# A change to a kernel

A Trainium2 kernel in Tile. Each change is traced through the code before it is run; then its result is given, and at the end why.

## The inputs

From the reference program:

~~~python
D_MODEL = 1024
BATCH = 1
SEQ = 512
DEPTH = 1
CTX_LEN = 256
GRID_W = 64
CHUNK = 128
RET_HEADS = 4
RET_DK = 256
RET_DV = 256
RET_W = RET_HEADS * RET_DK
ML_HEADS = 4
ML_DK = 256
ML_DV = 256
ML_W = ML_HEADS * ML_DK
CONV_W = 3
N_ML_GATES = 4 * ML_HEADS
N_GROUPS = 4
EXP_PER_GROUP = 8
N_EXPERTS = N_GROUPS * EXP_PER_GROUP
TOP_K = 2
D_EXPERT = 512
MOE_BLOCK = 128
DN_ALPHA = (2 * DEPTH) ** 0.25
DN_BETA = (8 * DEPTH) ** -0.25
ROPE_BASE = 10000.0
LN_EPS = 1e-5
NEG_INF = -1e30
IN_SIZES = [RET_W, RET_W, RET_W, RET_W, ML_W, ML_W, ML_W, ML_W, N_ML_GATES, D_MODEL, D_MODEL]
IN_COLS = int(sum(IN_SIZES))
IN_SPLITS = np.cumsum(IN_SIZES)[:-1].tolist()
kernel_name = "hybrid_retention_mlstm_hmoe_dit"
F32 = jnp.float32
_first_inputs = setup_inputs
_narrow_inputs = setup_inputs
~~~

The reference program's inputs, by name, type and shape:

~~~text
x: float32 [1, 512, 1024]
c: float32 [1, 1024]
ctx: float32 [1, 256, 1024]
c_ctx: float32 [1024]
w_ada: float32 [1, 1024, 6144]
b_ada: float32 [1, 6144]
w_in: float32 [1, 1024, 10256]
b_mgate: float32 [1, 16]
ml_conv_w: float32 [1, 3, 2048]
ml_conv_b: float32 [1, 2048]
ret_decay_logit: float32 [1, 2, 4]
w_ret_branch: float32 [1, 1024, 1024]
w_ml_branch: float32 [1, 1024, 1024]
w_out: float32 [1, 1024, 1024]
ln1_g: float32 [1, 1024]
ln1_b: float32 [1, 1024]
w_rg: float32 [1, 1024, 4]
b_rg: float32 [1, 4]
w_re: float32 [1, 1024, 32]
b_re: float32 [1, 32]
w_e1: float32 [1, 32, 1024, 512]
w_e3: float32 [1, 32, 1024, 512]
w_e2: float32 [1, 32, 512, 1024]
ln2_g: float32 [1, 1024]
ln2_b: float32 [1, 1024]
~~~

## The kernel

This version passes the check below. Parts that the changes do not touch are left out, as marked.

~~~python
from contextlib import ExitStack
import numpy as np
import concourse.bass as bass
import concourse.tile as tile
from concourse import mybir
from concourse.expressions import smin
F32 = mybir.dt.float32
F32R = mybir.dt.float32r
BF = mybir.dt.bfloat16
I32 = mybir.dt.int32
AF = mybir.ActivationFunctionType
OP = mybir.AluOpType
AX = mybir.AxisListType
PSUM = bass.MemoryType.PSUM
DRAM = bass.MemoryType.DRAM
P = 128
D = 1024
T = 512
# ... lines 19 to 21 left out
NE = 32
FE = 512
RING = (2, 6, 3)
NC = 112
YB = 2
# ... lines 27 to 47 left out
        np.eye(P, dtype=f),
# ... lines 49 to 58 left out
def build(tc, I, out, dbg=None):
    nc = tc.nc
    V, S, G, PE, SP = nc.vector, nc.scalar, nc.gpsimd, nc.tensor, nc.sync
    ES = ExitStack
    def dump(name, t):
        if dbg is not None and name in dbg:
# ... lines 65 to 69 left out
    dram = root.enter_context(tc.tile_pool(name="dram", bufs=1, space=DRAM))
# ... lines 71 to 74 left out
    y_d = dram.tile([NE * 64 + 1536, D], F32, name="y_d")
    u_d = dram.tile([4 * T, 256], F32, name="u_d")
    inv_d = dram.tile([32 * NC, 1], I32, name="inv_d")
# ... lines 78 to 87 left out
        V.tensor_scalar(b, v.bitcast(I32), 1, None, op0=OP.logical_shift_right)
# ... lines 89 to 107 left out
        S.activation(e, e, AF.Exp, scale=-1.0)
        z = new("z")
        V.tensor_scalar(z, e, 2.0, None, op0=OP.add)
# ... lines 111 to 117 left out
        V.scalar_tensor_tensor(w, w, 1.0, z, op0=OP.add, op1=OP.mult)
        V.tensor_scalar(z, x, 0.0, None, op0=OP.min)
# ... lines 120 to 144 left out
    def y_fill():
        plain = modp.tile([P, P], F32, name="plain")
        V.tensor_scalar(plain, aT[:, 0, 0:1].to_broadcast([P, P]), 0.0, 0.0, op0=OP.min, op1=OP.max)
        SP.dma_start(inv_d.rearrange("(s c) o -> s (c o)", c=NC), plain[0:32, 0:NC].bitcast(I32))
        for a in range(28):
            SP.dma_start(y_d[P * a:P * a + P, :].rearrange("p (a f) -> p a f", f=P),
                         plain.rearrange("p (o f) -> p o f", o=1).to_broadcast([P, NK, P]))
# ... lines 152 to 219 left out
    SP.dma_start(lg0, I["ret_decay_logit"][0].rearrange("(o a) b -> o (a b)", o=1).to_broadcast([P, 8]))
# ... lines 221 to 263 left out
    def modulated(v, js):
        dst, lo, hi = ((u_lat, 256, 768), (u_ctx, 0, 256))[v]
        rest = []
        for j in js:
# ... lines 268 to 271 left out
            if len(rest) > 1:
                rest.pop(0)()
        rest.pop()()
    first = [[pac.tile([P, T], F32, tag="acc", name="ps_q") for b in range(2)] for a in range(2)]
    EN = mybir.EngineType
    with tc.manual_schedule(engines={EN.PE, EN.DVE, EN.Activation}):
        pc = sps.tile([P, 512], F32, tag="pt", name="pc")[:, 0:16]
        PE.transpose(pc, crow, ident[0:16, 0:16])
        S.activation(csg, pc, AF.Tanh, scale=0.5)
        V.scalar_tensor_tensor(csg, csg, 1.0, pc, op0=OP.add, op1=OP.mult)
        V.tensor_scalar(cs, csg, 0.5, None, op0=OP.mult)
        for v in range(2):
            V.tensor_copy(cst.rearrange("p j (r v) -> p v j r", v=2)[:, v],
                          cs[:, 8 * v:8 * v + 8].rearrange("p (j o) -> p j o", o=1).to_broadcast([P, NK, 16]))
# ... lines 286 to 312 left out
    V.tensor_copy(lg, log_sigmoid(sp0, lg0, [P, 8], tag="lgs"))
# ... lines 314 to 392 left out
    G.memset(f32(v[0][:, :, 256:257]), 1.0)
    G.memset(f32(v[0][:, :, 257:258]), 0.0)
    G.memset(f32(v[1][:, :, 256:258]), 0.0)
# ... lines 396 to 398 left out
    def values(name, h):
        w = wcol(name, h)
        for pair in range(3):
            yield
            ps = pj.tile([P, 2, 256], F32, tag="pj", name="ps_v")
            for s in range(2):
                if pair == 0:
                    tok(ps[:, s, :], w, u_ctx, s)
                else:
                    tok(ps[:, s, :], w, u_lat, 2 * pair - 2 + s)
            split(v, ps, lambda a: a[:, 2 * pair:2 * pair + 2, 0:256])
    def gate_tok(name, h, dst, silu):
        w = wcol(name, h)
        for pair in range(2):
            yield
            ps = pj.tile([P, 2, 256], F32, tag="pj", name="ps_g")
            for s in range(2):
                yield
                tok(ps[:, s, :], w, u_lat, 2 * pair + s)
            d = dst[:, 2 * pair:2 * pair + 2, :]
# ... lines 419 to 456 left out
    def flush(pool=None):
        while late:
            late.pop(0)(pool)
# ... lines 460 to 473 left out
    def mod_rows():
        mw = mrs.enter_context(tc.tile_pool(name="mw", bufs=2, side="right"))
        for n in range(4):
            acc = mw.tile([P, D], F32, tag="macc", name="macc", bufs=1)
            G.memset(acc, 0.0)
            SP.dma_start(acc[0:1, :], I["b_ada"][0:1, (n + 2) * D:(n + 3) * D])
            for j in range(NK):
# ... lines 481 to 483 left out
                G.tensor_add(acc, acc, w)
# ... lines 485 to 493 left out
    r2 = rt_s.enter_context(tc.tile_pool(name="r2", bufs=2, reuse_waits="tile"))
# ... lines 495 to 500 left out
    def decay(h):
# ... lines 502 to 506 left out
        G.tensor_mul(e[:, 0:896], e[:, 0:896], t)
        S.activation(e[:, 896:], dpos[:, 512:1152], AF.Exp, scale=f)
        S.activation(t[:, 0:640], dneg[:, 0:640], AF.Exp, scale=b)
        G.tensor_add(e[:, 896:], e[:, 896:], t[:, 0:640])
        return e
    def rotate(dst, off, w, pss=()):
# ... lines 513 to 518 left out
        t1 = r2.tile([P, 2, T], F32, tag="rt1", name="rt1", bufs=1)
        t2 = r2.tile([P, 2, T], F32, tag="rt2", name="rt2", bufs=1)
        V.tensor_mul(t1[:, 0, :], pss[0], trig[:, 0, :])
        V.tensor_mul(t1[:, 1, :], pss[0], trig[:, 1, :])
        V.tensor_mul(t2[:, 0, :], pss[1], trig[:, 1, :])
        V.tensor_mul(t2[:, 1, :], pss[1], trig[:, 0, :])
        V.tensor_sub(t1[:, 0, :], t1[:, 0, :], t2[:, 0, :])
        V.tensor_add(t1[:, 1, :], t1[:, 1, :], t2[:, 1, :])
        split(dst, t1, lambda a: a[:, :, off:off + T])
# ... lines 528 to 538 left out
    def ret_att(h, dec, gate):
# ... lines 540 to 557 left out
        for n, (qh, kt) in enumerate(units):
# ... lines 559 to 565 left out
            hl = pend.pop(n)
# ... lines 567 to 574 left out
    for h in range(H):
# ... lines 576 to 585 left out
        nxt = ready.pop()
# ... lines 587 to 604 left out
        S.activation(y, ps, AF.Identity, bias=cw[:, f, 3:4], scale=cw[:, f, 1:2])
# ... lines 606 to 608 left out
        S.activation(t, y, AF.Tanh, scale=(1.0 if f < 8 else 16.0))
        V.scalar_tensor_tensor(y, t, 1.0, y, op0=OP.add, op1=OP.mult)
# ... lines 611 to 629 left out
    def neg_rows(h):
        nm = m2.tile([P, 2, T], F32, tag="nm", name="nm", bufs=1)
        for d in range(2):
            r = 4 * d + h
            ps = pj.tile([P, T], F32, tag="pj", name="ps_n")
            PE.matmul(ps, ident[0:8, r:r + 1].to_broadcast([8, P]), neg[d], start=True, stop=True)
            S.activation(nm[:, d, :], ps, AF.Copy)
        return nm
    def ml_att(h, nm, gate):
# ... lines 639 to 651 left out
        def front(n):
# ... lines 653 to 655 left out
            for d in range(2):
# ... lines 657 to 661 left out
                col = aT[:, kt, 4 * d + h:4 * d + h + 1]
                nmv = nm[:, d, qh * 256 + lo:qh * 256 + hi]
                wt = m2.tile([P, 256], F32, tag=f"w{d}", name=f"w{d}")
                if dg is None:
                    S.activation(wt[:, lo:hi], nmv, AF.Exp, bias=col)
                else:
                    po = 256 * d + (128 if (d == 1 and dg == 0) else 0)
                    V.scalar_tensor_tensor(wt[:, lo:hi], nmv, col, pen[:, po:po + hi - lo], op0=OP.add, op1=OP.min)
# ... lines 670 to 680 left out
        for n, (qh, kt) in enumerate(units):
# ... lines 682 to 688 left out
            res = pend.pop(n)
# ... lines 690 to 726 left out
    for h in range(H):
# ... lines 728 to 750 left out
        nxt = ready.pop()
# ... lines 752 to 795 left out
    def w_out(n):
# ... lines 797 to 800 left out
        SP.dma_start(g1, mod_d[0, c].rearrange("(o d) -> o d", o=1).to_broadcast([P, 256]))
        S.activation(g1, g1, AF.Copy, scale=0.5)
        G.tensor_mul(raw, raw, g1.rearrange("p (o f) -> p o f", o=1).to_broadcast([P, NK, 256]))
# ... lines 804 to 810 left out
    moec = root.enter_context(tc.tile_pool(name="moec", bufs=1))
    slots = []
# ... lines 813 to 837 left out
    gps = root.enter_context(tc.tile_pool(name="gps", bufs=1, space=PSUM))
# ... lines 839 to 843 left out
    def rows(pool, name, src):
        t = pool.tile([P, D], F32, name=name)
        SP.dma_start(t, src.rearrange("(o d) -> o d", o=1).to_broadcast([P, D]))
        return t
    l1g = rows(xp, "l1g", I["ln1_g"][0])
    l1b = rows(xp, "l1b", I["ln1_b"][0])
    xrs = [xp.tile([P, D], F32, name=f"xr{i}") for i in range(4)]
# ... lines 851 to 854 left out
    SP.dma_start(rb[:, 0:4], I["b_rg"][0:1, :].to_broadcast([P, 4]))
    SP.dma_start(rb[:, 4:36], I["b_re"][0:1, :].to_broadcast([P, 32]))
# ... lines 857 to 877 left out
    owni = moec.tile([P, 5], I32, name="owni")
    V.tensor_copy(owni, own)
    def permuted(name, src):
        t = p2.tile([P, D], F32, tag="up", name="rw")
        SP.dma_start(t, src.rearrange("(o d) -> o d", o=1).to_broadcast([P, D]))
# ... lines 883 to 887 left out
    V.tensor_scalar(sc2, sc2, 1.0, None, op0=OP.add)
    def rsqrt1(var, eps):
        v = p2.tile([P, 1], F32, tag="rnv", name="rs_v")
        V.tensor_scalar(v, var, eps, None, op0=OP.add)
# ... lines 892 to 911 left out
        live = dict(enumerate(gens))
# ... lines 913 to 932 left out
    def each(a, js):
        return fr[:, a, js].rearrange("p (j o) -> p j o", o=1).to_broadcast([P, 4, 36])
    pc = pr.tile([P, 144], F32, tag="ps_l", name="ps_c")
    for hf in range(2):
        js = slice(4 * hf, 4 * hf + 4)
        R = p2.tile([P, D], F32, tag="up", name="R")[:, 0:576].rearrange("p (j a e) -> p j a e", j=4, a=4)
        G.tensor_mul(R[:, :, 3, :], wr[:, js, :], each(2, js))
        G.tensor_mul(R[:, :, 2, :], wr[:, js, :], each(3, js))
        G.tensor_mul(R[:, :, 0, :], R[:, :, 2, :], each(1, js))
        G.tensor_mul(wr[:, js, :], R[:, :, 2, :], each(0, js))
# ... lines 943 to 949 left out
    def over(a, t, n):
        return a.rearrange("p (t o) -> p t o", o=1).to_broadcast([P, t, n])
    def first_max(src, nt, n, tag):
        m = p2.tile([P, 2], F32, tag="m" + tag, name="m")[:, 0:nt]
        V.reduce_max(m, src, axis=AX.X)
# ... lines 955 to 960 left out
        V.reduce_max(mx, c, axis=AX.X)
        yield
        return m, c, mx
    def route(i, nt, lt):
# ... lines 965 to 972 left out
        V.tensor_add(le.rearrange("p t (g e) -> p t g e", g=4), lt[:, :, 4:36].rearrange("p t (g e) -> p t g e", g=4),
                     out_[:, 0:nt].rearrange("p t (g o) -> p t g o", o=1).to_broadcast([P, nt, 4, 8]))
# ... lines 975 to 991 left out
        def ranked():
# ... lines 993 to 995 left out
            V.tensor_mul(rr, Ef, ps.rearrange("p t (o e) -> p t o e", o=1).to_broadcast([P, nt, 2, NE]))
# ... lines 997 to 1021 left out
    def affine(z, st, dst, gain, bias, by=lambda a: a):
        mv, rs = st
        V.scalar_tensor_tensor(by(dst), z, mv[:, 0:1], by(gain), op0=OP.subtract, op1=OP.mult)
        V.scalar_tensor_tensor(dst, dst, rs, bias, op0=OP.mult, op1=OP.add)
    def affine_a(z, st, dst, gain, bias, by=lambda a: a, eng=G):
# ... lines 1027 to 1029 left out
        S.activation(by(dst), z, AF.Identity, bias=nb, scale=rs)
        G.tensor_mul(dst, dst, gain)
        eng.tensor_add(dst, dst, bias)
    def one_hot(sg, i, e, GN):
        V.tensor_tensor(sg, iota[:, 0:64].rearrange("p (o s) -> p o s", o=1).to_broadcast([P, GN, 64]),
                        rm[:, i, e:e + GN].rearrange("p (e o) -> p e o", o=1).to_broadcast([P, GN, 64]), op=OP.is_equal)
# ... lines 1036 to 1041 left out
    def product(i, c, ks):
        if ks[0] == 0:
            pso[i, c] = gps.tile([P, 512], F32, tag=f"g{2 * i % 4 + c}", name="ps_o")
# ... lines 1045 to 1078 left out
        V.scalar_tensor_tensor(z, z, rs, l1b, op0=OP.mult, op1=OP.add)
# ... lines 1080 to 1113 left out
    with tc.manual_schedule(engines={EN.PE, EN.DVE, EN.Activation, EN.Pool}):
# ... lines 1115 to 1144 left out
        part_1(0, G)
# ... lines 1146 to 1150 left out
        part_2(0, G)
# ... lines 1152 to 1161 left out
        (cnt0, rank0, wts0), _ = run(route01, last_half(2))
        product(3, 1, range(3))
        turn(2)
        product(3, 1, range(3, 5))
        row_logits(2, 0)
        part_1(1, G)
        norm1(2)
        product(3, 1, range(5, 7))
        row_logits(2, 1)
        keep(2)
        cnt0()
        part_2(1, G)
        product(3, 1, range(7, 8))
        run(rank0())
        def logits(i, dst):
            yield from logits_a(i)
            yield
            while i not in TWO:
                yield
            yield from logits_b(i, dst)
        run(residual(3, 1))
        turn(3)
        row_logits(3, 0)
        row_logits(3, 1)
        run(first_norm(3), second(2), logits(2, lt2[:, 0, :]), wts0())
        new_up(2)
        norm2(2, affine_a)
        part_1(2, G)
        xg = [gps.tile([P, 2, 4, 64], F32, tag=f"g{a}", name="xg") for a in range(4)]
        for b in range(2):
            one_hot(sg0[:, b], b, 0, 4)
        gather_of(xg, sg0[:, 0], 0)
        def last_norm():
            yield from norm1_steps(3)
            yield from second(3)
            yield from logits_a(3)
            yield
            yield from logits_b(3, lt3[:, 0, :])
        (cnt2, rank2, wts2), *_ = run(route(2, 1, lt2), last_norm())
        cnt2()
        gather_of(xg, sg0[:, 1], 1)
        part_2(2, G)
        keep(3)
        new_up(3)
        lo, hi = slice(0, 5), slice(5, 8)
        norm2(3, affine_a, hi)
        norm2(3, affine, lo)
        run(rank2())
        one_hot(sg0[:, 2], 2, 0, 4)
        gather_of(xg, sg0[:, 2], 2)
        part_1(3, V, lo)
        (cnt3, rank3, wts3), = run(route(3, 1, lt3))
        cnt3()
        part_2(3, V, lo)
        part_1(3, G, hi)
        part_2(3, G, hi)
        run(rank3())
        one_hot(sg0[:, 3], 3, 0, 4)
        gather_of(xg, sg0[:, 3], 3)
        run(wts2(), wts3())
    cp = pr.tile([P, 512], F32, tag="ps_t", name="ps_c", bufs=2)[:, 0:NE]
    for b in range(4):
        PE.matmul(cp, ones, Eb[:, b, :], start=(b == 0), stop=(b == 3))
    cnt = moec.tile([P, NE], I32, name="cnt")
    V.tensor_copy(cnt, cp)
    nblk = moec.tile([P, NE], I32, name="nblk")
    V.tensor_scalar(nblk, cnt, 31, None, op0=OP.add)
    V.tensor_scalar(nblk, nblk, 5, None, op0=OP.logical_shift_right)
    wp.close()
    rights.close()
    ring_slots(RING[1], "right", root)
    po.close()
    mo = ES()
    ring_slots(RING[2], "left", mo)
    mr = mo.enter_context(tc.tile_pool(name="mr", bufs=2, side="right", reuse_waits="tile"))
    mb = mo.enter_context(tc.tile_pool(name="mb", bufs=2, reuse_waits="tile"))
    m1p = mo.enter_context(tc.tile_pool(name="m1p", bufs=1, reuse_waits="tile"))
    hps = mo.enter_context(tc.tile_pool(name="hps", bufs=2, space=PSUM))
    tps = mo.enter_context(tc.tile_pool(name="tps", bufs=1, space=PSUM))
    yps = mo.enter_context(tc.tile_pool(name="yps", bufs=1, space=PSUM))
# ... lines 1242 to 1248 stand in the diff
            V.tensor_copy(xT[:, :, a, :], xg[a][:, :, n, 32 * b:32 * b + 32])
        return xT
    def fetch(at, tag, bufs):
        xr = mr.tile([P, 256], F32, tag=tag, name="xr", bufs=bufs)
        G.indirect_dma_start(out=xr, out_offset=None, in_=u_d, in_offset=bass.IndirectOffsetOnAxis(ap=at, axis=0),
                             bounds_check=4 * T - 1, oob_is_err=False)
        return xr
    def facing(xr, b, pool, tag):
        pt = pool.tile([P, 512], F32, tag=tag, name="ps_x")[:, 0:256].rearrange("p (c q) -> p c q", c=2)
        for c in range(2):
            PE.transpose(pt[:, c, :], xr[:, c * P:(c + 1) * P], ident)
        xT = slots_of(b)
        V.tensor_copy(xT.rearrange("p c a s -> p c (a s)"), pt)
        return xT
    def stored(o):
        for q_ in scat:
            tc.declare_no_dep(o.ins, q_.ins, reason="each slot has its own rows")
        scat.append(o)
    def gated(tag):
        return mr.tile([64, 256], F32, tag=tag, name=tag, bufs=1)
    def swiglu(ps, t):
        S.activation(t, ps[0:64, 0:256], AF.Tanh, scale=0.5)
        V.scalar_tensor_tensor(t, t, 1.0, ps[0:64, 0:256], op0=OP.add, op1=OP.mult)
        V.scalar_tensor_tensor(t, t, 0.5, ps[64:128, 0:256], op0=OP.mult, op1=OP.mult)
        return t
    def turned(h):
        pt = tps.tile([P, 512], F32, tag="tp", name="ps_ht")[:, 0:P].rearrange("p (c s) -> p c s", c=2)
        for c in range(2):
            PE.transpose(pt[:, c, :], h[:, c * P:(c + 1) * P], ident[0:64, 0:64])
        hT = mb.tile([P, 2, 64], F32, tag="hT", name="hT", bufs=4)
        S.activation(hT, pt, AF.Copy)
        return hT
    def hidden_q(x, w, t):
        ps = hps.tile([P, 512], F32, tag="ph", name="ps_h")
        for kt in range(NK):
            for a in range(4):
                PE.matmul(ps[32 * a:32 * a + 32, 0:256], x[:, kt % 2, kt // 2, :],
                          w[a // 2][:, kt, 256 * (a % 2):256 * (a % 2) + 256],
                          start=(kt == 0), stop=(kt == NK - 1))
        return swiglu(ps, t)
    def output_q(h, w2, yq):
        hT = turned(h)
        py = yps.tile([P, 512], F32, tag="py", name="ps_y")
        for kt in range(4):
            for a in range(4):
                PE.matmul(py[32 * a:32 * a + 32, 0:256], hT[:, kt % 2, 32 * (kt // 2):32 * (kt // 2) + 32],
                          w2[:, kt, 256 * a:256 * a + 256], start=(kt == 0), stop=(kt == 3))
# ... lines 1296 to 1319 stand in the diff
        load(n)
    for b in range(4):
# ... lines 1322 to 1328 stand in the diff
        nil = m1p.tile([P, NE], F32, tag="nil", name="nil")
        V.memset(nil, 0.0)
        V.tensor_tensor_scan(obase, ov, nil, 0.0, op0=OP.add, op1=OP.add)
        V.tensor_sub(obase, obase, ov)
        V.tensor_scalar(ocol, obase, 2.0 * NE, None, op0=OP.add)
        V.tensor_scalar(obase, obase, 32.0, 64.0 * NE, op0=OP.mult, op1=OP.add)
        sel = m1p.tile([P, 3, 8], F32, name="sel")
        rr = mr.tile([P, 8, NE], F32, tag="yq", name="rr", bufs=1)
        E8 = Ea.rearrange("p i k e -> p (i k) e")
        for a, src in enumerate((eoff, obase)):
            V.tensor_mul(rr, E8, src.rearrange("p (o e) -> p o e", o=1).to_broadcast([P, 8, NE]))
            V.reduce_sum(sel[:, a, :], rr, axis=AX.X)
        r8 = rank.rearrange("p i k -> p (i k)")
        V.scalar_tensor_tensor(sel[:, 1, :], sel[:, 1, :], -64.0, sel[:, 0, :], op0=OP.add, op1=OP.subtract)
        V.tensor_scalar(sel[:, 2, :], r8, 63.5, None, op0=OP.is_gt)
        V.tensor_mul(sel[:, 1, :], sel[:, 1, :], sel[:, 2, :])
        V.tensor_add(sel[:, 0, :], sel[:, 0, :], sel[:, 1, :])
        V.tensor_add(yrow.rearrange("p i k -> p (i k)"), sel[:, 0, :], r8)
        rb8 = m1p.tile([P, 8], I32, name="rb8")
        V.tensor_copy(rb8, r8)
        V.tensor_scalar(rb8, rb8, 5, None, op0=OP.logical_shift_right)
        V.tensor_scalar(sel[:, 0, :], sel[:, 0, :], 1.0 / 32, None, op0=OP.mult)
        V.scalar_tensor_tensor(sel[:, 0, :], r8, float(NC), sel[:, 0, :], op0=OP.mult, op1=OP.add)
        pos = m1p.tile([P, 8], I32, name="pos")
        V.scalar_tensor_tensor(pos, rb8, 1.0 - 32 * NC, sel[:, 0, :], op0=OP.mult, op1=OP.add)
    tok = []
    for n in range(8):
        q_ = G.indirect_dma_start(out=inv_d, out_offset=bass.IndirectOffsetOnAxis(ap=pos[:, n:n + 1], axis=0),
                                  in_=owni[:, n // 2:n // 2 + 1], in_offset=None, bounds_check=32 * NC - 1, oob_is_err=False)
        for o in tok:
            tc.declare_no_dep(q_.ins, o.ins, reason="each assignment has its own slot")
        tok.append(q_)
# ... lines 1361 to 1368 stand in the diff
            n = nb
            if e + 1 < NE:
                nb = nc.values_load(nblk[0:1, e + 1:e + 2], min_val=0, max_val=16)
            yt = mr.tile([P, 512], F32, tag="yt", name="yt", bufs=YB)
# ... lines 1373 to 1391 stand in the diff
            for m in range(3):
                load(3 * e + m + sum(RING))
    issue.close()
    def slot(n, name):
        pool, tag = slots[n % sum(RING)]
        return pool.tile([P, 4, D], F32, tag=tag, name=name)
    x1 = slot(96, "x1")
    SP.dma_start(x1, x1_d.rearrange("(i p) d -> p i d", p=P))
    l2 = slot(97, "l2")
    for a, name in enumerate(("ln2_g", "ln2_b")):
        SP.dma_start(l2[:, a, :], I[name][0:1, :].to_broadcast([P, D]))
    ys = [slot(98 + k, "ys") for k in range(2)]
    p2 = mb
    dg = l2[:, 2, :].rearrange("p (a q) -> p a q", q=P)
    for i in range(4):
        for k in range(2):
            V.tensor_scalar(dg[:, 2 * i + k, :], ident, wk[:, i, k:k + 1], None, op0=OP.mult)
    for i in range(4):
        for k in range(2):
            G.indirect_dma_start(out=ys[k][:, i, :], out_offset=None, in_=y_d,
                                 in_offset=bass.IndirectOffsetOnAxis(ap=yrow[:, i, k:k + 1], axis=0),
                                 bounds_check=64 * NE + 1535, oob_is_err=False)
    zs = []
    for i in range(4):
        banks = ((gps, "g0"), (gps, "g1")), ((gps, "g2"), (gps, "g3")), ((hps, "ph"), (hps, "ph")), ((yps, "py"), (tps, "tp"))
        zs.append([pool.tile([P, 512], F32, tag=tag, name="ps_z") for pool, tag in banks[i]])
        for c, ps in enumerate(zs[i]):
            PE.matmul(ps, ident, x1[:, i, 512 * c:512 * c + 512], start=True, stop=False)
    def total(i):
        for k in range(2 if i else 1):
            for c, ps in enumerate(zs[i]):
                PE.matmul(ps, dg[:, 2 * i + k, :], ys[k][:, i, 512 * c:512 * c + 512], start=False, stop=(k == 1 or i == 0))
        if i == 0:
            for c, ps in enumerate(zs[i]):
                h = slice(512 * c, 512 * c + 512)
                V.scalar_tensor_tensor(x1[:, i, h], ys[1][:, i, h], wk[:, i, 1:2], ps, op0=OP.mult, op1=OP.add)
            zs[i] = [x1[:, i, 0:512], x1[:, i, 512:1024]]
        bn = p2.tile([P, 2, 6], F32, tag="bn", name="bn")
        for c, ps in enumerate(zs[i]):
            V.bn_stats(bn[:, c, :], ps)
            yield
        mv, rs = yield from aggregate(bn, EPS / ALPHA ** 2)
        if i == 3:
            for c, ps in enumerate(zs[i]):
                h = slice(512 * c, 512 * c + 512)
                V.scalar_tensor_tensor(x1[:, i, h], ps, mv[:, 0:1], l2[:, 0, h], op0=OP.subtract, op1=OP.mult)
            for c in range(2):
                h = slice(512 * c, 512 * c + 512)
                V.scalar_tensor_tensor(x1[:, i, h], x1[:, i, h], rs, l2[:, 1, h], op0=OP.mult, op1=OP.add)
                SP.dma_start(out[i * P:(i + 1) * P, h], x1[:, i, h])
            return
        nb = p2.tile([P, 1], F32, tag="nb", name="nb")
        V.scalar_tensor_tensor(nb, mv[:, 0:1], -1.0, rs, op0=OP.mult, op1=OP.mult)
        for c, ps in enumerate(zs[i]):
            S.activation(x1[:, i, 512 * c:512 * c + 512], ps, AF.Identity, bias=nb, scale=rs)
    def finish_row(i):
        for c in range(2):
            h = slice(512 * c, 512 * c + 512)
            z = x1[:, i, h]
            V.tensor_mul(z, z, l2[:, 0, h])
            yield
            G.tensor_add(z, z, l2[:, 1, h])
            SP.dma_start(out[i * P:(i + 1) * P, h], z)
    for i in range(4):
        run(total(i))
        if i in (1, 2):
            run(finish_row(i - 1))
    run(finish_row(2))
    mo.close()
    root.close()
_INS = ["x", "c", "ctx", "c_ctx", "w_ada", "b_ada", "w_in", "b_mgate", "ml_conv_w", "ml_conv_b", "ret_decay_logit",
        "w_ret_branch", "w_ml_branch", "w_out", "ln1_g", "ln1_b", "w_rg", "b_rg", "w_re", "b_re",
        "w_e1", "w_e3", "w_e2", "ln2_g", "ln2_b"]
def kernel(**inputs):
    import concourse.bacc as bacc
    from concourse.bass_utils import run_bass_kernel_spmd
    nc = bacc.Bacc("TRN2", target_bir_lowering=False, num_devices=1)
    arrays, aps = {}, {}
    for name, a in [(n, inputs[n]) for n in _INS] + list(constants().items()):
        a = np.ascontiguousarray(a)
# ... lines 1472 to 1478 left out
~~~

## The check

Each version is built for the chip and then run in the instruction-level simulator with its race detector on. The run must end, and the outputs must be finite and agree with the reference within bounds. A version can fail by a data race, a semaphore race, a deadlock, NaN or inf, wrong values, a read of memory that it has not written, or a refusal by the build. The simulator fills memory that was never written with NaN and refuses most reads of bytes that still belong to an earlier tile. Tile gives a tile its slot at its first write; tiles of one tag take their slots in the order in which the code first writes them, while other ready work may be reordered; a deadlock over slots is found when the kernel is built.

## Change 1, to the kernel above

~~~diff
--- before.py
+++ after.py
@@ -1242,7 +1242,7 @@
     g2q = m1p.tile([P, 256], F32, name="g2q")
     scat = []
     def slots_of(b):
-        return mb.tile([P, 2, 4, 32], F32, tag=f"xT{b}", name="xT", bufs=1 if b else 2)
+        return mb.tile([P, 2, 4, 32], F32, tag=f"xT{b}", name="xT", bufs=1 if b == 2 else 2)
     def slots_in(n, b):
         xT = slots_of(b)
         for a in range(4):
@@ -1296,24 +1296,27 @@
         V.tensor_mul(yq, py[:, 0:256], g2q)
     def several(e, w, n, yq):
         base = nc.values_load(ocol[0:1, e:e + 1], min_val=2 * NE, max_val=2 * NE + 32)
-        def some(col):
+        def rows(col, tag="xr2"):
             ix = mr.tile([P, 1], I32, tag="ix", name="ix", bufs=2)
             G.tensor_copy(ix, inv[:, bass.ds(col, 1)])
-            x = facing(fetch(ix, "xr2", 2), 2, tps, "tp")
-            output_q(hidden_q(x, w, gated("t")), w[2], yq)
+            return fetch(ix, tag, 2)
+        def some(col, xr):
+            output_q(hidden_q(facing(xr, 2, tps, "tp"), w, gated("t")), w[2], yq)
             for a in range(4):
-                stored(G.dma_start(y_d[bass.ds(col * 32, 32), 256 * a:256 * a + 256], yq[32 * a:32 * a + 32, :]))
+                stored(S.dma_start(y_d[bass.ds(col * 32, 32), 256 * a:256 * a + 256], yq[32 * a:32 * a + 32, :]))
         tc.mark_branch_hint_location(f"more{e}d", smin(n >> 2, 1), engines={EN.PE})
-        some(base)
+        xa, xb = rows(base), rows(base + 1)
+        some(base, xa)
         with tc.If(n > 3, label=f"more{e}d"):
-            some(base + 1)
+            some(base + 1, xb)
             with tc.If(n > 4):
-                some(base + 2)
+                xa, xb = rows(base + 2, "xr3"), rows(base + 3, "xr3")
+                some(base + 2, xa)
                 with tc.If(n > 5):
-                    some(base + 3)
+                    some(base + 3, xb)
                     with tc.If(n > 6):
                         with tc.For_i(6, n) as i:
-                            some(base + i - 2)
+                            some(base + i - 2, rows(base + i - 2))
     issue = ES()
     issue.enter_context(tc.manual_schedule(engines={EN.SP}))
     for n in range(RING[0], sum(RING)):
@@ -1322,7 +1325,7 @@
         SP.dma_start(g2q[32 * b:32 * b + 32, :], mod_d[3, 256 * b:256 * b + 256].rearrange("(o d) -> o d", o=1).to_broadcast([32, 256]))
     nb = nc.values_load(nblk[0:1, 0:1], min_val=0, max_val=16)
     with tc.manual_schedule(engines={EN.DVE}):
-        xnext = slots_in(0, 0)
+        xnext = [slots_in(0, b) for b in range(2)]
         ov = m1p.tile([P, NE], F32, tag="ov", name="ov")
         V.tensor_scalar(ov, nblk, -2.0, 0.0, op0=OP.add, op1=OP.max)
         V.scalar_tensor_tensor(ov, ov, 0.5, ov, op0=OP.is_gt, op1=OP.add)
@@ -1361,8 +1364,10 @@
     inv = m1p.tile([P, NC], I32, name="inv")
     for a in range(4):
         G.dma_start(inv[32 * a:32 * a + 32, :], inv_d.rearrange("(s c) o -> s (c o)", c=NC))
-    V.tensor_tensor(inv, inv, owni[:, 4:5].to_broadcast([P, NC]), op=OP.add)
-    xr = {e: fetch(inv[:, 2 * e:2 * e + 1], "xr", 2) for e in (4, 5)}
+    G.tensor_tensor(inv, inv, owni[:, 4:5].to_broadcast([P, NC]), op=OP.add)
+    def fetch_both(e):
+        return [fetch(inv[:, 2 * e + b:2 * e + b + 1], f"xr{b}", 2) for b in range(2)]
+    xr = {e: fetch_both(e) for e in (4, 5)}
     with tc.manual_schedule(engines={EN.PE}):
         for e in range(NE):
             w = W.pop(e)
@@ -1373,19 +1378,19 @@
             yq = mr.tile([P, 256], F32, tag="yq", name="yq", bufs=1)
             xT = xnext
             tc.mark_branch_hint_location(f"more{e}a", smin(n >> 1, 1), engines={EN.PE})
-            t0 = hidden_q(xT, w, gated("t0"))
+            t0 = hidden_q(xT[0], w, gated("t0"))
             if e + 1 < 4:
-                xnext = slots_in(e + 1, 0)
+                xnext = [slots_in(e + 1, b) for b in range(2)]
             elif e + 1 < NE:
-                xnext = facing(xr.pop(e + 1), 0, *((tps, "tp") if e == 3 else (gps, f"g{e % 4}")))
+                pair = xr.pop(e + 1)
+                xnext = [facing(pair[b], b, *((tps, "tp") if e == 3 else (gps, f"g{2 * (e % 2) + b}"))) for b in range(2)]
                 if e + 3 < NE:
-                    xr[e + 3] = fetch(inv[:, 2 * e + 6:2 * e + 7], "xr", 2)
+                    xr[e + 3] = fetch_both(e + 3)
             output_q(t0, w[2], yt[:, 0:256])
             stored(S.dma_start(y_d[e * 64:e * 64 + 32, :].rearrange("s (a f) -> a s f", a=4), yt[:, 0:256]))
             with tc.If(n >= 2, label=f"more{e}a"):
                 tc.mark_branch_hint_location(f"more{e}c", smin(n // 3, 1), engines={EN.PE})
-                x1 = slots_in(e, 1) if e < 4 else facing(fetch(inv[:, 2 * e + 1:2 * e + 2], "xr1", 1), 1, tps, "tp")
-                output_q(hidden_q(x1, w, gated("t1")), w[2], yt[:, 256:512])
+                output_q(hidden_q(xT[1], w, gated("t1")), w[2], yt[:, 256:512])
                 stored(S.dma_start(y_d[e * 64 + 32:e * 64 + 64, :].rearrange("s (a f) -> a s f", a=4), yt[:, 256:512]))
                 with tc.If(n > 2, label=f"more{e}c"):
                     several(e, w, n, yq)
~~~

### Trace

**1. The hunks, in order.**
- `slots_of`: tag `xT1` goes from 1 to 2 buffers; `xT0` stays at 2 and `xT2` at 1.
- `several`: fetching moves from `some` into `rows` (tags `ix`, `xr2`, `xr3`), two blocks at a time outside the `For_i`; the `y_d` stores move from `G` to `S`.
- Before the loop: `xnext` becomes a pair of `slots_in` tiles.
- The `inv` add moves from `V` to `G`; `fetch_both` fills tags `xr0` and `xr1`, 2 buffers each.
- Expert loop: both blocks of the next expert are built ahead, in banks `g{2 * (e % 2) + b}` (or `tp` twice at e=3). The `If` uses `xT[1]`.

**2. Names.** Does the inner `rows` break the outer `rows(pool, name, src)`? It is local to `several`, so the outer name is untouched. `xr` holds lists, and `pair[b]` indexes them. The old in-loop `x1` is gone; the later `x1 = slot(96, "x1")` binds its own. No name is left unbound.

**3. The `inv` add on `G`.** `G.tensor_tensor(inv, inv, owni[:, 4:5].to_broadcast([P, NC]), op=OP.add)` has SBUF operands that are all I32. The Trainium skill's GPSIMD page says such an add is an exact wrapping integer add on that engine, and no PSUM is involved. The four `G.dma_start(inv[32 * a...])` writes precede it, and the fetches read it as indices. Could a fetch read stale columns, since the Q7 cores run apart? These are tile accesses outside any critical section, so Tile derives the read-after-write wait on the add's completion. This closes with that dependency.

**4. Index columns.** `inv[:, 2 * e + b:2 * e + b + 1]` runs from column 8 (e=4, b=0) to 63 (e=31, b=1), below NC=112. When an expert has n=1, its column 2e+1 may have received no scatter. `y_fill` writes all `32 * NC` words of `inv_d` with `plain`, which is min then max against 0.0, hence zero bits. The index is then 0 plus `owni[:, 4]`, an offset every filled entry gets too, and `bounds_check=4 * T - 1` guards the fetch. The unused block therefore reads an ordinary row of `u_d`.

In `several`, base is at most 96. `rows(base + 1)` reaches 97 and `rows(base + 3)` reaches 99. The loop's last i is 15, giving 96+13=109, still below 112. The speculative reads stay in bounds, and only `some` stores.

**5. First trips, e=0 to 3.** `slots_in(0, b)` takes xT0 slot 0 and xT1 slot 0. At e=0, `hidden_q(xT[0], ...)` runs, then `slots_in(1, b)` takes slot 1 of each tag. `output_q(hidden_q(xT[1], ...))` in the `If` reads slot 0 of xT1. At e=1, `slots_in(2, 1)` needs slot 0 again; its last reader is e=0's `If`, earlier in PE's manual order. At e=2, `slots_in(3, b)` makes the last read of `xg`. No cycle arises, and two buffers are exactly what the look-ahead uses.

Is the second half of `xg` present? The slice is `32 * b:32 * b + 32` of 64, so b=1 reads 32..63, which `one_hot` and `gather_of` cover as 64 slots.

**6. e=3, both transposes through `tp`.** `tps` has one buffer. PE issues hidden_q(3), b=0's two transposes, then b=1's, then `turned`. b=1's first write waits for DVE's `tensor_copy` of b=0, which waits only on b=0's transposes and an xT0 slot. That slot belonged to e=2 and was freed after hidden_q(2). For xT1 the slot of e=2 is freed by e=2's `If`. `turned` then waits for b=1's copy. The chain is serial and ends.

**7. Middle trip, e=4 and e=5.** e=4 writes g0 and g1, e=5 writes g2 and g3, and e=6 returns to g0 and g1. `xg` holds these four banks until the reads at e=2, so e=4 finds them free once those copies finish. Each pt is its own bank, so PE writing g1 while DVE reads g0 is no same-bank collision; the PSUM page forbids only that. Banks in total: 4 for `gps`, 2 for `hps`, 1 each for `tps` and `yps`, making 8, unchanged.

**8. The fetch ring.** xr0 and xr1 each hold experts 4 and 5. At e=3 the pair for 4 is popped and transposed before `fetch_both(6)`, which reuses those slots after PE's reads. At e=28 it fetches 31. At e=30 `xr.pop(31)` succeeds; at e=31 neither branch runs. Counts agree.

**9. `several` by n.** n=3: columns base and base+1 are fetched, xa is used, xb is not. n=4: both are used. n=5: xr3 receives base+2 and base+3, and only base+2 is used. n=8: i=6, 7 read base+4 and base+5, giving blocks 2..7 in all.

Can slots deadlock? xr2's third tile, inside `For_i`, needs one of two slots; xa's only readers are the transposes in `some(base, xa)`, before every inner `If`. `ix` has two buffers, each freed after its DMA reads it. xT2 has one buffer, written in PE's order.

What of xb, written by a DMA outside an `If` and read only inside it? On the untaken path the next xr2 writer must still wait on that DMA. Tile must carry the write dependency past the branch; the slot's next tile needs the release, which depends on all accessors, the DMA included. No printed line defeats it, though this is the newest kind of access.

**10. Stores on `S`.** `S.dma_start(y_d[bass.ds(col * 32, 32), ...], yq[32 * a:...])` is a plain F32 copy on HWDGE, with no cast. Highest row is 109*32+32=3520, within 3584. `values_load` names no engine subset, and `S` already issues `y_d` stores. `yq` has one buffer; its next `V.tensor_mul` waits for the DMA reads, which stay tracked because `stored` waives only pairs of stores. Those pairs write disjoint columns of one block or the rows of different blocks. On ACT's FIFO the store waits for DVE's multiply, whose inputs come from earlier activations, so no cycle. The final `y_d` gather is not in `scat` and still depends on all stores.

**11. Space.** Growth is xT1 1 KiB, xr0 plus xr1 1 KiB over the old `xr` and `xr1`, and xr3 2 KiB: 4 KiB per partition. The eleven ring slots are 11*16=176 KiB. `mr` is about 4 (yt) + 1 (yq) + 3 (gated) + 8 (xr) = 16 KiB plus `ix`; `mb` about 7.5 KiB; `m1p` about 1.8 KiB. That makes some 201.5 KiB before the root and `moec` pools, whose tiles are partly left out, against about 208 usable. The total cannot be formed; the headroom stays the open doubt.

**12. Weighing.** No race, cycle, bad index or unwritten read is met in the printed lines. The riskiest new access is xb, prefetched outside the `If` that reads it; the release depending on every accessor closes it. The remaining risk is a build refusal for 4 KiB of SBUF, then a slot problem at the nested branches. The forecast is a pass.

Verdict before the run: it passes the check (chance of passing: 75 in 100).

### Result

The version passed the check. It also gave the right result on a Trainium2 chip.

## Why change 1 passed

A near version deadlocked:

~~~text
DeadlockException: Deadlock detected!
Tile xr_10507 (needed by I-10504, BassTileConditionalBlock from kernel.py::1312) is waiting for a slot of tag 'xr2' of pool 'mr' (bufs=2); only 1 of that tag's slots is held (by xr_10361), but this control-flow block can't start until as many are free as its body uses.
If the tiles on a line above must be live at the same time, raise bufs= for their tag or give some of them another tag.
  line 1480, in kernel: with tile.TileContext(nc, schedule_with_timeline_sim=True) as tc:
~~~

From that version to this one:

~~~diff
--- before.py
+++ after.py
@@ -1297,8 +1297,8 @@
     def several(e, w, n, yq):
         base = nc.values_load(ocol[0:1, e:e + 1], min_val=2 * NE, max_val=2 * NE + 32)
-        def rows(col):
+        def rows(col, tag="xr2"):
             ix = mr.tile([P, 1], I32, tag="ix", name="ix", bufs=2)
             G.tensor_copy(ix, inv[:, bass.ds(col, 1)])
-            return fetch(ix, "xr2", 2)
+            return fetch(ix, tag, 2)
         def some(col, xr):
             output_q(hidden_q(facing(xr, 2, tps, "tp"), w, gated("t")), w[2], yq)
@@ -1311,5 +1311,5 @@
             some(base + 1, xb)
             with tc.If(n > 4):
-                xa, xb = rows(base + 2), rows(base + 3)
+                xa, xb = rows(base + 2, "xr3"), rows(base + 3, "xr3")
                 some(base + 2, xa)
                 with tc.If(n > 5):
~~~

The easiest place to break was slot supply for the fetches inside nested `If` blocks. The deciding rule comes from the message: a control-flow block "can't start until as many are free as its body uses". In the near version the body under `with tc.If(n > 4):` took two `xr2` tiles at once, `rows(base + 2), rows(base + 3)`, and its inner `For_i` took that tag too. `xr2` has `bufs=2`, and one slot was held by xr_10361, likely the `xb` fetched outside by `xa, xb = rows(base), rows(base + 1)`. One held plus two needed exceeds two. The diff's numbering puts the named block at that `If`.

The fix is `rows(base + 2, "xr3"), rows(base + 3, "xr3")`. The body then needs two `xr3` slots, which no tile fetched outside holds, and one `xr2` slot for `rows(base + i - 2)` in the loop. One `xr2` held plus one needed makes two, which fits.

Other risks close as well: `xT1` has two buffers for the look-ahead, the banks `g0` to `g3` alternate in pairs, and `base + 13` is at most 109, below `NC`.

The trace in hindsight. The forecast was right. Step 9 came nearest the decision, but it counted only the `For_i` tile, "needs one of two slots", and not `xb`'s slot against the whole body's need, nor did it credit `xr3`. In step 12, "the release depending on every accessor closes it" does not cover the slot shortage: the near version has the same release and deadlocks. The separate tag closes it, with one `xr2` slot held and one needed.

The other counts recompute: columns 8 to 63, row 3520 of 3584, 4 KiB growth. Step 11 rested on left-out pools; the passing build settles that space sufficed. At step 9's open point on an untaken `If` the check met no fault, though nothing printed shows which branches its input took; the chip run gave the right result for its input.

To carry over. When fetches are moved ahead of nested conditional blocks, count for each tag the slots held at a block's start by tiles that its body does not use, plus the slots (at most `bufs`) that its whole body uses, inner blocks included, against `bufs`; a tile fetched outside the block counts as held until its release.
